# A change to a kernel

A Trainium2 kernel in raw Bass. Each change is traced through the code before it is run; then its result is given, and at the end why.

## The inputs

From the reference program:

~~~python
D_MODEL = 2048
BATCH = 1
SEQ = 256
DEPTH = 1
GLA_HEADS = 4
GLA_DK = 256
GLA_DV = 512
GLA_GATE_RANK = 16
GLA_GATE_TEMP = 16.0
GLA_CHUNK = 64
DSA_HEADS = 16
DSA_HEAD_DIM = 128
IDX_HEADS = 16
IDX_DIM = 64
DSA_TOPK = 256
DSA_QBLOCK = 128
MEM_LEN = 256
XATTN_HEADS = 4
XATTN_HEAD_DIM = D_MODEL // XATTN_HEADS
PEER_HEADS = 8
PEER_NKEYS = 128
PEER_NEXPERTS = PEER_NKEYS * PEER_NKEYS
PEER_KEY_DIM = 256
PEER_HALF = PEER_KEY_DIM // 2
PEER_TOPK = 16
PEER_BLOCK = 64
ROPE_THETA = 10000.0
RMS_EPS = 1e-6
IN_WIDTHS = (
    GLA_HEADS * GLA_DK,
    GLA_HEADS * GLA_DK,
    GLA_HEADS * GLA_DV,
    GLA_HEADS * GLA_DV,
    GLA_GATE_RANK,
    DSA_HEADS * DSA_HEAD_DIM,
    DSA_HEAD_DIM,
    DSA_HEAD_DIM,
    IDX_HEADS * IDX_DIM,
    IDX_DIM,
    IDX_HEADS,
    D_MODEL,
    D_MODEL,
)
IN_DIM = sum(IN_WIDTHS)
kernel_name = "hybrid_gla_dsa_peer_block"
_drawn_inputs = setup_inputs
def setup_inputs(seed: int = 0) -> dict:
    key = jax.random.key(seed)
    ks = jax.random.split(key, 24)
    f32 = jnp.float32
    D = D_MODEL
    L = DEPTH
    def nrm(k, shape, scale):
        return jax.random.normal(k, shape, f32) * scale
    def gain(k, shape):
        return 1.0 + 0.02 * jax.random.normal(k, shape, f32)
    return {
        "x": nrm(ks[0], (BATCH, SEQ, D), 1.0),
        "mem": nrm(ks[1], (BATCH, MEM_LEN, D), 1.0),
        "positions": jnp.broadcast_to(jnp.arange(SEQ, dtype=jnp.int32), (BATCH, SEQ)),
        "norm_mix_g": gain(ks[2], (L, D)),
        "w_in": nrm(ks[3], (L, D, IN_DIM), D ** -0.5),
        "gla_gate_w2": nrm(ks[4], (L, GLA_GATE_RANK, GLA_HEADS * GLA_DK), GLA_GATE_RANK ** -0.5),
        "gla_gate_b": nrm(ks[5], (L, GLA_HEADS * GLA_DK), 0.1),
        "gla_head_norm_g": gain(ks[6], (L, GLA_HEADS, GLA_DV)),
        "w_proj_gla": nrm(ks[7], (L, GLA_HEADS * GLA_DV, D), (GLA_HEADS * GLA_DV) ** -0.5),
        "w_proj_dsa": nrm(ks[8], (L, DSA_HEADS * DSA_HEAD_DIM, D), (DSA_HEADS * DSA_HEAD_DIM) ** -0.5),
        "w_out": nrm(ks[9], (L, D, D), D ** -0.5),
        "norm_x_g": gain(ks[10], (L, D)),
        "norm_mem_g": gain(ks[11], (L, D)),
        "w_xq": nrm(ks[12], (L, D, XATTN_HEADS * XATTN_HEAD_DIM), D ** -0.5),
        "w_xk": nrm(ks[13], (L, D, XATTN_HEADS * XATTN_HEAD_DIM), D ** -0.5),
        "w_xv": nrm(ks[14], (L, D, XATTN_HEADS * XATTN_HEAD_DIM), D ** -0.5),
        "w_xo": nrm(ks[15], (L, XATTN_HEADS * XATTN_HEAD_DIM, D), (XATTN_HEADS * XATTN_HEAD_DIM) ** -0.5),
        "norm_ffn_g": gain(ks[16], (L, D)),
        "peer_wq": nrm(ks[17], (L, D, PEER_HEADS * PEER_KEY_DIM), D ** -0.5),
        "peer_sub_keys": nrm(ks[18], (L, PEER_HEADS, 2, PEER_NKEYS, PEER_HALF), PEER_HALF ** -0.5),
        "peer_u": nrm(ks[19], (L, PEER_NEXPERTS, D), D ** -0.5),
        "peer_v": nrm(ks[20], (L, PEER_NEXPERTS, D), 0.5),
        "norm_final_g": gain(ks[21], (D,)),
    }
def setup_inputs(seed=0):
    import zlib
    import numpy as np
    out = dict(_drawn_inputs(seed))
    spreads = {}
    factors = {'gla_head_norm_g': 2.787,
     'norm_x_g': 4.819,
     'norm_mem_g': 3.886,
     'norm_final_g': 7.622,
     'norm_ffn_g': 5.867}
    for name, (base, spread) in spreads.items():
        noise = np.random.default_rng([zlib.crc32(name.encode()), seed]).standard_normal(out[name].shape)
        drawn = base * np.exp(spread * noise) if base else spread * noise
        out[name] = jnp.asarray(drawn.astype(out[name].dtype))
    for name, factor in factors.items():
        out[name] = (out[name] * factor).astype(out[name].dtype)
    return out
~~~

## The kernel

This version passes the check below. Parts that the changes do not touch are left out, as marked.

~~~python
from contextlib import ExitStack, contextmanager
import numpy as np
import concourse.bass as bass
from concourse import mybir
F32 = mybir.dt.float32
F32R = mybir.dt.float32r
I32 = mybir.dt.int32
U32 = mybir.dt.uint32
ALU = mybir.AluOpType
ACT = mybir.ActivationFunctionType
AX = mybir.AxisListType
P = 128
T = 256
TT = T // P
D = 2048
KT = D // P
# ... lines 17 to 25 left out
PEER_H, NKEYS, PTOP = 8, 128, 16
GROUPS = TT * PEER_H
RING = 8
BATCH = 4
VCOLS = D // 2
PLACES = 8
SPREAD = 16
# ... lines 33 to 49 left out
XO = XQ + 4
PQ = XO + 4
# ... lines 52 to 82 left out
class Chain:
    def __init__(self, eng, sem, apart):
        self.eng, self.sem, self.apart, self.base, self.n = eng, sem, apart, 0, 0
    def __call__(self, *steps):
        for ins in steps:
            ins.then_inc(self.sem, 1)
            self.n += 1
        self.apart(self.sem, self.base + self.n)
# ... lines 91 to 100 left out
        self.eng, self.met, self.value = eng, met, eng.alloc_register("wait_value")
# ... lines 102 to 111 left out
def hybrid_block(nc, a):
    ctx = ExitStack()
    sems = {}
    def sem(name):
        if name not in sems:
            sems[name] = ctx.enter_context(nc.semaphore(name))
        return sems[name]
    base = (nc.sbuf_base + 63) // 64 * 64
    K = 1024
    def sb(name, shape, at, dt=F32):
        return nc.alloc_sbuf_tensor_at("b_" + name, [P] + list(shape), dt, offset=base + int(at))[:]
    RAW, HI, LO, ACTV, ATTN, HT, SCR, MRG, WRK, SML = (0, 32 * K, 48 * K, 64 * K, 96 * K, 128 * K, 144 * K, 160 * K,
# ... lines 124 to 132 left out
    scr = sb("scr", [KT, T], SCR)
    merged = sb("merged", [KT, T], MRG)
    xN = sb("xN", [TT, D], MRG)
# ... lines 136 to 174 left out
    hN = sb("hN", [TT, D], WRK)
    xnN = sb("xnN", [TT, D], HT)
# ... lines 177 to 187 left out
    spread = sb("spread", [T, NKEYS], RAW)
    row_hot = sb("row_hot", [RING, NKEYS], MRG)
    col_hot = sb("col_hot", [SPREAD, NKEYS], MRG + 8 * K)
    e_hi = sb("e_hi", [2, BATCH, T], MRG, F32R)
    e_lo = sb("e_lo", [2, BATCH, T], MRG + 8 * K, F32R)
# ... lines 193 to 224 left out
    gsum = sb("gsum", [8], s2 + 96)
    stat = sb("stat", [8], s2 + 128)
# ... lines 227 to 248 left out
    def load_pair(sp, apart, p, sources):
        for c, (w, col) in enumerate(sources):
            rows = w.rearrange("(q k p) n -> q p k n", q=UQ, p=P)
            for q in range(UQ):
                apart(w_split, unit(p, c, q) - 2 * UQ + 1)
                sp.dma_start(raw[:, UQ * c + q], rows[q][:, :, bass.ds(col, CH)]).then_inc(w_landed[UQ * c + q], 16)
    def split_high(act, p, c):
        for q in range(UQ):
            act.wait_ge(w_landed[UQ * c + q], p * 16 + 16)
            wait(act, units_used, unit(p, c, q) - UQ + 1)
            act.activation(w_hi[:, q], raw[:, UQ * c + q], ACT.Copy).then_inc(w_high, 1)
    def split_low(dve, p, c):
        for q in range(UQ):
            dve.wait_ge(w_high, unit(p, c, q) + 1)
            dve.tensor_tensor(w_lo[:, q], raw[:, UQ * c + q], w_hi[:, q].bitcast(F32), ALU.subtract).then_inc(w_split, 1)
# ... lines 264 to 282 left out
    def evacuating(eng, split, p, evac, last=False):
        split(eng, p, 1)
        evac(p, 0)
        if not last:
            split(eng, p + 1, 0)
        evac(p, 1)
    def nothing(p, c):
# ... lines 290 to 296 left out
    def squares(eng, tag, src, quarters, on_activation=True):
        for q in quarters:
            k = slice(4 * q, 4 * q + 4)
            if on_activation:
                eng.activation(scr[:, k], src[:, k], ACT.Square).then_inc(sem("squares_activation"), 1)
            else:
                eng.tensor_tensor(scr[:, k], src[:, k], src[:, k], ALU.mult).then_inc(sem("squares_vector"), 1)
    def sum_tiles(dve, tag):
# ... lines 305 to 308 left out
        dve.tensor_reduce(rstd, scr.rearrange("p k t -> p t k"), AX.X, ALU.add).then_inc(sem("tile_sums"), 1)
# ... lines 310 to 312 left out
    def norm_root(act, tag):
        act.wait_ge(sem("norm_sums"), nth(NORMS, tag) + 1)
        act.activation(rstd, bank[6][:, 0:T], ACT.Sqrt, scale=1.0 / D, bias=const(EPSC)).then_inc(sem("norm_root"), 1)
    def norm_scale(dve, link, tag, src, row, quarters=range(4)):
# ... lines 317 to 326 left out
    def operand_high(act, tag, src, hi):
        for q in range(4):
            if tag in NORMS:
                normed(act, tag, q + 1)
            act.activation(hi[:, 4 * q:4 * q + 4], src[:, 4 * q:4 * q + 4], ACT.Copy).then_inc(sem("operand_high"), 1)
# ... lines 332 to 334 left out
    def operand_low(eng, tag, src, hi, lo, pool=False, quarters=range(4)):
        for q in quarters:
            if (q in LOW_BY_POOL[tag]) == pool:
                eng.wait_ge(sem("operand_high"), nth(OPERANDS, tag, 4) + q + 1)
                s = slice(4 * q, 4 * q + 4)
                eng.tensor_tensor(lo[:, s], src[:, s], hi[:, s].bitcast(F32), ALU.subtract
                                  ).then_inc(sem("operand_low_pool" if pool else "operand_low"), 1)
    def operand_ready(eng, tag, quarters=4):
        for pool in (False, True):
            n = sum((q in LOW_BY_POOL[tag]) == pool for q in range(quarters))
            if n:
                eng.wait_ge(sem("operand_low_pool" if pool else "operand_low"), lows_before(tag, pool) + n)
    TURNED = ("x", "mem")
    def turn_in(pe, tag, src, steps=range(8)):
        before = nth(TURNED, tag, 8)
        for j in steps:
            wait(pe, sem("copied_in"), before + j - 3 if j > 3 else 0)
            for k in range(2):
                for t in range(TT):
                    mm = pe.transpose(bank[2 + j % 4][:, k * T + t * P:k * T + (t + 1) * P],
                                      src[:, t, (2 * j + k) * P:(2 * j + k + 1) * P], ident)
            mm.then_inc(sem("turned_in"), 1)
    def copy_in(act, tag, dst, steps=range(8)):
        before = nth(TURNED, tag, 8)
        for j in steps:
            act.wait_ge(sem("turned_in"), before + j + 1)
            act.activation(dst[:, 2 * j:2 * j + 2], bank[2 + j % 4].rearrange("p (k t) -> p k t", k=2),
                           ACT.Copy).then_inc(sem("copied_in"), 1)
    def row_tile(k, first=False):
        return u_first[:, k - RING // 2] if first and RING // 2 <= k < RING else u_ring[:, k % RING]
    def over(eng, lo, hi, body):
        if hi - lo == 1:
            body(lo)
        else:
            with eng.Fori(lo, hi) as i:
                body(i)
    FIRST_DQ, LAST_DQ = 2 * DQ, 2 * GB - 1
    def chunk_in(s, lo, hi):
        return not isinstance(s, int) or lo <= s <= hi
    u_landed = [sem(f"u_landed{s}") for s in range(RING)]
    v_landed = [sem(f"v_landed{s}") for s in range(4)]
    w_in = a["w_in"][0]
    def square(name):
        return a[name][0]
    block = ctx.enter_context(nc.Block())
# ... lines 380 to 387 stand in the diff
            with sp.Fori(lo, hi) as i:
                load_pair(sp, apart, first + i, [(w, i * 2 * CH + col + c * CH) for c in range(2)])
        def gated(first, gate, w):
            with sp.Fori(0, 4) as i:
                load_pair(sp, apart, i * 2 + first, [(w_in, i * 2 * CH + COL[gate] + c * CH) for c in range(2)])
                load_pair(sp, apart, i * 2 + first + 1, [(w, i * 2 * CH + c * CH) for c in range(2)])
        stream(DQ, 0, 4, w_in, COL["d_q"])
        gated(GB, "gate_b", square("w_proj_dsa"))
        with sp.Fori(0, GLA_H) as h:
            load_pair(sp, apart, h * 3 + GL, [(w_in, h * DK + COL[n]) for n in ("g_q", "g_k")])
            load_pair(sp, apart, h * 3 + GL + 1, [(w_in, h * DV + COL["g_v"] + c * CH) for c in range(2)])
            load_pair(sp, apart, h * 3 + GL + 2, [(w_in, h * DV + COL["g_r"] + c * CH) for c in range(2)])
        gated(GA, "gate_a", square("w_proj_gla"))
        for first, name in ((XK, "w_xk"), (WO, "w_out"), (XV, "w_xv"), (XQ, "w_xq"), (XO, "w_xo"), (PQ, "peer_wq")):
            stream(first, 0, 4, square(name))
        sp.wait_ge(sem("dotted"), GROUPS * PTOP)
        v_rows = a["peer_v"][0]
        def load_values(b, first=False):
            for n in range(4 * BATCH):
                if not (first and n < 4):
                    apart(sem("v_split"), b * 4 * BATCH + (n - 3))
                rows = v_rows[bass.ds(b * 2 * BATCH * P + n // 2 * P, P)]
                sp.dma_start(v_raw[:, n % 4], rows[:, n % 2 * VCOLS:(n % 2 + 1) * VCOLS]).then_inc(v_landed[n % 4], 16)
        load_values(0, first=True)
        with sp.Fori(1, NKEYS // (2 * BATCH)) as b:
            load_values(b)
        sp.wait_ge(sem("v_split"), 2 * NKEYS - 2)
        sp.dma_start(gfin, a["norm_final_g"].partition_broadcast(P)).then_inc(sem("final_gain_landed"), 16)
        for t in range(TT):
            for n in range(4):
                sp.wait_ge(sem("out_ready"), 4 * t + n + 1)
                sp.dma_start(a["out"][0, t * P:(t + 1) * P, n * 512:(n + 1) * 512], hN[:, t, n * 512:(n + 1) * 512]
                             ).then_inc(sem("out_stored"), 16)
        sp.wait_ge(sem("out_stored"), 16 * TT * 4)
    @block.gpsimd
    def _(pool):
        apart = Apart(pool, sem("keep_ready"))
# ... lines 425 to 429 left out
        operand_low(pool, "x", scr, act_hi, act_lo, pool=True)
# ... lines 431 to 436 left out
        operand_low(pool, "mem", scr, act_hi, act_lo, pool=True)
        operand_low(pool, "merged", merged, att_hi, att_lo, pool=True)
        operand_low(pool, "h2", scr, att_hi, att_lo, pool=True)
        pool.wait_ge(sem("cross_scored"), XH)
        pool.dma_start(skN, a["peer_sub_keys"][0].rearrange("h s n d -> n (h s) d")).then_inc(sem("keys_landed"), 16)
        operand_low(pool, "h3", scr, att_hi, att_lo, pool=True)
        normed(pool, "h3")
        pool.wait_ge(sem("h_rows"), 8)
        for t in range(TT):
            pool.dma_start(xnN[:, t], a["norm_ffn_g"][0].partition_broadcast(P)).then_inc(sem("ffn_gain_landed"), 16)
        u_rows = a["peer_u"][0]
        def gather_rows(g, slot, early=False, chunk=None):
            pool.wait_ge(sem("routed"), g + 1)
            if not early:
                apart(sem("dotted"), g * PTOP + (1 - RING))
            pool.tensor_copy(stage_idx[:, slot], idx_all[:, bass.ds(g * PTOP, PTOP)]).then_inc(sem("idx_staged"), 1)
            apart(sem("idx_staged"), g + 1)
            for k in range(PTOP):
                if early and k == 0:
                    pool.wait_ge(units_used, unit(PQ, 0))
                if early and k == RING // 2:
                    pool.wait_ge(w_split, unit(END, 0))
                if early and k == RING + RING // 2:
                    pool.wait_ge(units_used, unit(END, 0))
                if not early or k >= RING:
                    apart(sem("dotted"), g * PTOP + (k - RING + 1))
# ... lines 463 to 473 stand in the diff
                    pool.wait_ge(sem("tables_turned"), c // PEER_H + 1)
                apart(sem("places_marked"), before)
                apart(sem("rows_marked"), before if count == SPREAD else 8 * SPREAD)
                pool.tensor_copy(stage_place, turned[:, :, bass.ds(c * SPREAD, SPREAD)]).then_inc(sem("place_staged"), 1)
                apart(sem("place_staged"), c + 1)
            for k in range(count) if part is None else range(4 * part, 4 * part + 4):
                if not isinstance(c, int) or c > 0:
                    apart(sem("token_spread"), c * SPREAD + (k + 1 - SPREAD))
                pool.tensor_scalar(col_hot[:, k], consts[:, C_IOTA:], stage_place[:, 1, k:k + 1], None, ALU.is_equal
                                   ).then_inc(sem("places_marked"), 1)
                if count == SPREAD:
                    if not isinstance(c, int) or c > 0 or k >= RING:
                        apart(sem("token_spread"), c * SPREAD + (k + 1 - RING))
                    pool.tensor_scalar(row_hot[:, k % RING], consts[:, C_IOTA:], stage_place[:, 0, k:k + 1],
                                       stage_place[:, 2, k:k + 1], ALU.is_equal, ALU.mult).then_inc(sem("rows_marked"), 1)
        gather_rows(0, 0, early=True)
        pool.wait_ge(sem("sims_ready"), PEER_H)
        gather_rows(1, 1)
# ... lines 492 to 505 stand in the diff
        for dst, src in ((gain_rows[G_MIX:G_X], a["norm_mix_g"][0].rearrange("(k p) -> k p", p=P)),
                         (gain_rows[G_X:G_MEM], a["norm_x_g"][0].rearrange("(k p) -> k p", p=P)),
                         (gain_rows[G_MEM:G_FFN], a["norm_mem_g"][0].rearrange("(k p) -> k p", p=P)),
                         (gain_rows[G_FFN:G_HEAD], a["norm_ffn_g"][0].rearrange("(k p) -> k p", p=P)),
                         (gain_rows[G_HEAD:G_BIAS], a["gla_head_norm_g"][0].rearrange("h (k p) -> (h k) p", p=P)),
# ... lines 511 to 517 stand in the diff
                          w_in[:, COL[name]:COL[name] + w].rearrange("(k p) n -> p k n", p=P)).then_inc(sem("small_landed"), 16)
        copy_in(act, "x", hT)
        act.wait_ge(sem("copied_in"), 8)
        squares(act, "x", hT, (0, 2))
        act.wait_ge(sem("gains_turned"), 1)
        act.activation(gains, bank[7][:, 0:G_ROWS], ACT.Copy).then_inc(sem("gains_ready"), 1)
        norm_root(act, "x")
        split_high(act, 0, 0)
        operand_high(act, "x", scr, act_hi)
# ... lines 527 to 529 left out
        def swap_halves(src, w, done):
            for s in range(0, P, w):
                o = s ^ w
                ins = act.activation(swap[s:s + w, 0:src.shape[1]], src[o:o + w], ACT.Copy)
            ins.then_inc(done, 1)
        act.wait_ge(sem("small_done"), 5)
        operand_ready(act, "x")
# ... lines 537 to 539 left out
        act.activation(vdN, bank[4][:, 0:TT * DH].rearrange("p (t d) -> p t d", t=TT), ACT.Copy)
        act.activation(idx_w, bank[5][:, 0:TT * IDX_H].rearrange("p (t h) -> p t h", t=TT), ACT.Copy, scale=IDX_H ** -0.5)
        act.activation(g_low[0:RANK], bank[7][0:RANK, 0:T], ACT.Copy).then_inc(sem("small_copied"), 1)
# ... lines 543 to 548 left out
        def dsa_exp(j, par):
            for hh in range(2):
                n = 2 * par + hh
                act.wait_ge(sem("dsa_max"), j * 2 + hh + 1)
                for t, (lo, hi) in enumerate(((0, 1), (1, 3))):
                    ins = act.activation(probs[:, n, lo:hi], probs[:, n, lo:hi], ACT.Exp,
                                         bias=negmax[:, 2 * n + t:2 * n + t + 1], accum_out=psums[:, 2 * n + t:2 * n + t + 1])
                ins.then_inc(sem("dsa_exp"), 1)
        def dsa_copy_turned(j, par):
            for hh in range(2):
                n = 2 * par + hh
                act.wait_ge(sem("dsa_turned"), j * 2 + hh + 1)
                act.activation(probs[:, n], bank[2 + n][:, 0:3 * P].rearrange("p (b t) -> p b t", b=3), ACT.Copy
# ... lines 562 to 574 left out
        def swap_queries(p, c):
# ... lines 576 to 579 left out
            swap_halves(proj[c], (IDX_D if chunk_in(s, 0, FIRST_DQ - 1) and isinstance(s, int) else DH) // 2, sem("swapped"))
# ... lines 581 to 592 left out
        def gate_step(first, gate_evac=sigmoid_gate):
# ... lines 594 to 610 left out
        def gla_head(h):
# ... lines 612 to 618 left out
            def evac_qk(p, c):
# ... lines 620 to 622 left out
                act.activation((qg, kg)[c], proj[c], ACT.Copy, scale=(DK ** -0.5, 1.0)[c]).then_inc(bank_free[c], 1)
            def evac_v(p, c):
                multiplied(act, p, c)
                act.activation(vg[:, :, c * CH:(c + 1) * CH], proj[c], ACT.Copy).then_inc(bank_free[c], 1)
# ... lines 627 to 647 left out
            act.activation(att_hi[:, bass.ds(h * 4, 4)], onorm, ACT.Copy).then_inc(sem("gla_high"), 1)
# ... lines 649 to 671 left out
        def copy_out(dst, lead):
            def evac(p, c):
                multiplied(act, p, c)
                act.activation(dst(p - lead, c), proj[c], ACT.Copy).then_inc(bank_free[c], 1)
            return evac
        def run(first, lo, hi, evac):
            over(act, lo, hi, lambda i: evacuating(act, split_high, i + first, evac))
# ... lines 679 to 689 left out
        evacuating(act, split_high, XV + 2, copy_out(values_at, XV))
        operand_high(act, "h2", scr, att_hi)
        run(XV, 3, 4, copy_out(values_at, XV))
        operand_ready(act, "h2")
        def cross_exp(h):
            act.wait_ge(sem("cross_max"), h + 1)
            for t in range(TT):
                n = 2 * (h % 2) + t
                ins = act.activation(px[:, h % 2, t], bank[2 + h % 2][:, t * T:(t + 1) * T], ACT.Exp, scale=XD ** -0.5,
                                     bias=negmax[:, n:n + 1], accum_out=psums[:, n:n + 1])
            ins.then_inc(sem("cross_exp"), 1)
        def cross_copy_turned(h):
            act.wait_ge(sem("cross_turned"), h + 1)
            act.activation(pxT[:, h % 2], bank[4 + h % 2].rearrange("p (m t) -> p m t", m=2), ACT.Copy
                           ).then_inc(sem("cross_probsT"), 1)
        def cross_high(h):
            act.wait_ge(sem("cross_out"), h + 1)
            for n in range(2):
                ins = act.activation(act_hi[:, 4 * h + 2 * n:4 * h + 2 * n + 2], bank[6 + n].rearrange("p (e t) -> p e t", e=2),
                                     ACT.Copy)
            ins.then_inc(sem("cross_high"), 1)
        for h in range(XH):
            def evac(p, c, h=h):
                multiplied(act, p, c)
                wait(act, sem("cross_scored"), h - 1)
                act.activation(qx[:, h % 2, 2 * c:2 * c + 2], proj[c], ACT.Copy).then_inc(bank_free[c], 1)
                if c == 0:
                    if h >= 2:
                        cross_high(h - 2)
                    if h >= 1:
                        cross_exp(h - 1)
                elif h >= 1:
                    cross_copy_turned(h - 1)
            evacuating(act, split_high, XQ + h, evac)
# ... lines 724 to 727 left out
        run(XO, 0, 4, nothing)
        act.wait_ge(bank_free[1], PQ)
        squares(act, "h3", hT, (0, 2))
        for j in range(8):
            act.wait_ge(sem("rows_turned"), j + 1)
            act.activation(hN[:, j // 4, (j % 4) * 512:(j % 4 + 1) * 512], bank[2 + j % 4], ACT.Copy).then_inc(sem("h_rows"), 1)
        norm_root(act, "h3")
        operand_high(act, "h3", scr, att_hi)
        for n in range(4):
# ... lines 737 to 747 stand in the diff
            def evac(p, c):
# ... lines 749 to 755 stand in the diff
                for t in range(TT):
                    dst = sims[:, bass.ds(i * 2 + (t * PEER_H + c), 1)].rearrange("p g s n -> p (g s) n")
                    ins = act.activation(dst, view[:, :, t], ACT.Copy)
                ins.then_inc(sem("sims_ready"), 1)
        act.wait_ge(sem("keys_ready"), 4)
        def gate_exp(g):
            act.wait_ge(sem("cands_ready"), g + 1)
            act.activation(egate, cv, ACT.Exp, bias=stat[:, 4:5], accum_out=stat[:, 5:6]).then_inc(sem("gate_exped"), 1)
        def spread_out(c):
            for m in range(SPREAD // 4):
                act.wait_ge(sem("token_spread"), c * SPREAD + 4 * m + 4)
                act.activation(spread[:, bass.ds(c * SPREAD + 4 * m, 4)], bank[m % 2].rearrange("p (t i) -> p t i", t=4),
                               ACT.Copy).then_inc(sem("spread_copied"), 1)
        def turned_tables(t):
            act.wait_ge(sem("tables_in_bank"), t + 1)
            act.activation(turned[:, :, t * P:(t + 1) * P], bank[0][:, 0:3 * P].rearrange("p (n t) -> p n t", n=3), ACT.Copy
                           ).then_inc(sem("tables_turned"), 1)
        def expert_gelu(g):
# ... lines 774 to 793 stand in the diff
        peer_pair(PQ + 2, 2)
        gate_exp(1)
        peer_pair(PQ + 3, 3, last=True)
        expert_gelu(0)
        gate_exp(2)
        with act.Fori(1, 8) as g:
            expert_gelu(g)
# ... lines 801 to 821 stand in the diff
        ins.then_inc(sem("out_squares"), 1)
        act.wait_ge(sem("out_summed"), 1)
        act.activation(stat[:, 6:8], stat[:, 6:8], ACT.Sqrt, scale=1.0 / D, bias=const(EPSC)).then_inc(sem("out_root"), 1)
# ... lines 825 to 832 stand in the diff
        norm_sum(pe, "x")
        pe.wait_ge(sem("small_landed"), 16 * 6)
        pe.wait_ge(sem("copied_in"), 8)
        pe.wait_ge(sem("gains_ready"), 1)
        def small(out, lhs, rhs):
            for k in range(KT):
                normed(pe, "x", k // 4 + 1)
                mm = pe.matmul(out, lhs(k), rhs(k), start=(k == 0), stop=(k == KT - 1))
            return mm
        small(bank[2][:, 0:T], lambda k: small_w[:, k, 0:P], lambda k: scr[:, k]).then_inc(sem("small_done"), 1)
        small(bank[3][:, 0:T], lambda k: small_w[:, k, P:2 * P], lambda k: scr[:, k]).then_inc(sem("small_done"), 1)
        for t in range(TT):
            mm = small(bank[4][:, t * DH:(t + 1) * DH], lambda k: scr[:, k, t * P:(t + 1) * P],
                       lambda k: small_w[:, k, 2 * P:3 * P])
        mm.then_inc(sem("small_done"), 1)
        for t in range(TT):
            mm = small(bank[5][:, t * IDX_H:(t + 1) * IDX_H], lambda k: scr[:, k, t * P:(t + 1) * P],
                       lambda k: small_w[:, k, 3 * P:3 * P + IDX_H])
        mm.then_inc(sem("small_done"), 1)
        small(bank[7][0:RANK, 0:T], lambda k: small_w[:, k, 3 * P + IDX_H:], lambda k: scr[:, k]).then_inc(sem("small_done"), 1)
        operand_ready(pe, "x")
        def index_scores(s):
# ... lines 855 to 858 left out
            for h in range(4 * s, 4 * s + 4):
                wait(pe, sem("idx_relued"), h - 3)
                c, n, x = s % 2, h // 2 % 2, slice(IDX_D * (h % 2), IDX_D * (h % 2 + 1))
# ... lines 862 to 864 left out
        def dsa_logits(j, par):
            if isinstance(j, int) and j < 2:
                pe.wait_ge(sem("idx_relued"), IDX_H)
            pe.wait_ge(sem("roped"), j + (FIRST_DQ + 1))
            for hh in range(2):
                q, b = qbuf[:, par, hh], bank[2 + 2 * par + hh]
                pe.matmul(b[:, 0:P], q[:, 0:P], kdT[:, 0:P], start=True, stop=True)
                pe.matmul(b[:, P:3 * P], q[:, P:T], kdT, start=True, stop=True).then_inc(sem("dsa_logits"), 1)
        def dsa_turn(j, par):
            for hh in range(2):
                n = 2 * par + hh
# ... lines 876 to 982 left out
        def run(first, lo, hi, hi_op, lo_op, tokens_out=False):
            def step(i):
                for c in range(2):
                    multiply(pe, i + first, c, hi_op, lo_op, tokens_out)
            over(pe, lo, hi, step)
# ... lines 988 to 1035 left out
        pe.wait_ge(bank_free[1], PQ)
# ... lines 1037 to 1053 left out
        def peer_pair(i):
# ... lines 1055 to 1058 left out
            for c in range(2):
                pe.wait_ge(bank_free[c], i + PQ + 1)
# ... lines 1061 to 1070 left out
        def turn_tables(t):
            pe.wait_ge(sem("weights_ready"), (t + 1) * PEER_H)
            wait(pe, sem("spread_copied"), t * P // 4)
# ... lines 1074 to 1077 left out
        def spread_weights(c, first=False, shared=False):
            for k in range(SPREAD):
                if k % 4 == 0 and not (first and k < 8):
                    pe.wait_ge(sem("spread_copied"), c * (SPREAD // 4) + (k // 4 - 1))
                if not shared:
                    pe.wait_ge(sem("places_marked"), c * SPREAD + k + 1)
                elif k < PLACES:
                    pe.wait_ge(sem("places_marked"), c * PLACES + (8 * (SPREAD - PLACES) + k + 1))
                elif k % 4 == 0:
                    pe.wait_ge(sem("more_places"), c * ((SPREAD - PLACES) // 4) + ((k - PLACES) // 4 + 1 - 2 * (SPREAD - PLACES)))
                if shared:
                    pe.wait_ge(sem("rows_ready"), c * SPREAD + (k + 1 - P))
                else:
                    pe.wait_ge(sem("rows_marked"), c * SPREAD + k + 1)
# ... lines 1092 to 1097 left out
        def values(b, last=False):
            for n in range(4 * BATCH):
                if n % (2 * BATCH) == 0:
                    pe.wait_ge(sem("e_split"), b * 2 + (n // (2 * BATCH) + 1))
                pe.wait_ge(sem("v_split"), b * 4 * BATCH + n + 1)
                slot, i, v = n // (2 * BATCH), n // 2 % BATCH, n % 2
# ... lines 1104 to 1109 left out
                mm.then_inc(sem("v_used"), 1)
        pe.wait_ge(sem("sims_ready"), PEER_H)
        seed(range(2, 8))
        turn_tables(0)
        spread_weights(0, first=True)
# ... lines 1115 to 1119 left out
        pe.wait_ge(sem("spread_copied"), T // 4)
# ... lines 1121 to 1125 left out
    def _(dve):
        link = Chain(dve, sem("vector_step"), Apart(dve, sem("ones_ready")))
# ... lines 1128 to 1238 left out
        def branch_b(i):
            def merge_b(p, c):
                multiplied(dve, p, c)
                dve.tensor_tensor(merged[:, bass.ds(i * 4 + 2 * c, 2)], proj[c], sg[:, c], ALU.mult).then_inc(bank_free[c], 1)
# ... lines 1243 to 1256 left out
        dve.scalar_tensor_tensor(out=ge.rearrange(flat), in0=gz.rearrange(flat), scalar=-1.0, in1=gz.rearrange(flat),
                                 op0=ALU.mult, op1=ALU.max).then_inc(sem("gate_abs"), 1)
# ... lines 1259 to 1261 left out
        link(dve.scalar_tensor_tensor(out=gz.rearrange(flat), in0=gz.rearrange(flat), scalar=0.0, in1=ge.rearrange(flat),
                                      op0=ALU.min, op1=ALU.subtract))
# ... lines 1264 to 1271 left out
        def gla_head(h):
            def level_diff(lev):
# ... lines 1274 to 1276 left out
                dve.tensor_tensor(decay[lev % 2].rearrange(blocks, m=2 * m), c, c[:, :, m - 1:m].broadcast_to([P, T // m, 2 * m]),
                                  ALU.subtract).then_inc(sem("gla_diff"), 1)
# ... lines 1279 to 1290 left out
            def levels_added(lo, hi):
                for lev in range(lo, hi):
# ... lines 1293 to 1299 left out
                    if lev == 1:
                        dve.tensor_tensor(attn[:, 0:3:2], src, m, ALU.mult).then_inc(sem("gla_added"), 1)
                        continue
                    dve.tensor_tensor(masked, src, m, ALU.mult).then_inc(sem("gla_added"), 1)
# ... lines 1304 to 1330 left out
            dve.tensor_tensor(onorm, onorm, swish, ALU.mult).then_inc(sem("gla_gated"), 1)
            dve.wait_ge(sem("gla_high"), h + 1)
            o = bass.ds(h * 4, 4)
            dve.tensor_tensor(att_lo[:, o], onorm, att_hi[:, o].bitcast(F32), ALU.subtract).then_inc(sem("gla_operand"), 1)
# ... lines 1335 to 1337 left out
        def merge_a(i):
            def evac(p, c):
                multiplied(dve, p, c)
                link(dve.tensor_tensor(sg[:, c], proj[c], sg[:, c], ALU.mult))
                m = merged[:, bass.ds(i * 4 + 2 * c, 2)]
                dve.tensor_tensor(m, m, sg[:, c], ALU.add).then_inc(bank_free[c], 1)
# ... lines 1344 to 1359 left out
        def run(first, lo, hi, evac=None):
            def step(i):
                def add_residual(p, c):
                    multiplied(dve, p, c)
                    r = hT[:, bass.ds(i * 4 + 2 * c, 2)]
                    dve.tensor_tensor(r, r, proj[c], ALU.add).then_inc(bank_free[c], 1)
                evacuating(dve, split_low, i + first, evac or add_residual)
            over(dve, lo, hi, step)
        run(XK, 0, 4, nothing)
        run(WO, 0, 4)
        run(XV, 0, 1, nothing)
        sum_tiles(dve, "h2")
        run(XV, 1, 2, nothing)
        norm_scale(dve, link, "h2", hT, G_X, range(2))
        split_low(dve, XV + 2, 1)
        norm_scale(dve, link, "h2", hT, G_X, range(2, 4))
        split_low(dve, XV + 3, 0)
        run(XV, 3, 4, nothing)
        def cross_max(h):
            dve.wait_ge(sem("cross_scored"), h + 1)
            m = negmax[:, 2 * (h % 2):2 * (h % 2) + 2]
            link(dve.tensor_reduce(m, bank[2 + h % 2].rearrange("p (t m) -> p t m", t=TT), AX.X, ALU.max))
            dve.tensor_scalar(m, m, -(XD ** -0.5), None, ALU.mult).then_inc(sem("cross_max"), 1)
        def cross_probs(h):
            n = 2 * (h % 2)
            dve.wait_ge(sem("cross_exp"), h + 1)
            link(dve.reciprocal(prec[:, n:n + 2], psums[:, n:n + 2]))
            for t in range(TT):
                ins = dve.tensor_scalar(px[:, h % 2, t], px[:, h % 2, t], prec[:, n + t:n + t + 1], None, ALU.mult)
            ins.then_inc(sem("cross_probs"), 1)
        def cross_low(h):
            dve.wait_ge(sem("cross_high"), h + 1)
            for n in range(2):
                o = slice(4 * h + 2 * n, 4 * h + 2 * n + 2)
                ins = dve.tensor_tensor(act_lo[:, o], bank[6 + n].rearrange("p (e t) -> p e t", e=2), act_hi[:, o].bitcast(F32),
                                        ALU.subtract)
            ins.then_inc(sem("cross_operand"), 1)
        for h in range(XH):
# ... lines 1398 to 1403 left out
            evacuating(dve, split_low, XQ + h, attend)
# ... lines 1405 to 1407 left out
        cross_low(XH - 1)
        run(XO, 0, 4)
        dve.wait_ge(bank_free[1], PQ)
        squares(dve, "h3", hT, (1, 3), on_activation=False)
        sum_tiles(dve, "h3")
        norm_scale(dve, link, "h3", hT, G_FFN, range(2))
        for q in (2, 3):
# ... lines 1415 to 1427 stand in the diff
                 *[dve.match_replace(rest, v[:, 0:8], src, TAKEN) for v, i, src, rest in rows])
            link(*[dve.max(v[:, 8:16], rest) for v, i, src, rest in rows])
            link(*[dve.max_index(i[:, 8:16], v[:, 8:16], rest) for v, i, src, rest in rows])
        wide = [P, PTOP, PTOP]
        iota = consts[:, C_IOTA:C_IOTA + PTOP].unsqueeze(1).broadcast_to(wide)
        def route(g):
            at = bass.ds(g * PTOP, PTOP)
            link(dve.tensor_copy(sc, sims[:, bass.ds(g, 1)].rearrange("p g s n -> p (g s) n")))
# ... lines 1436 to 1441 left out
            dve.tensor_scalar(stat[:, 4:5], cv[:, 0:1], -1.0, None, ALU.mult).then_inc(sem("cands_ready"), 1)
            link(dve.tensor_scalar(cpart[:, 0], ci, 4, None, ALU.logical_shift_right),
                 dve.tensor_scalar(cpart[:, 1], ci, PTOP - 1, None, ALU.bitwise_and))
# ... lines 1445 to 1448 left out
            link(*[dve.tensor_tensor(hot[s], hot[s], tif[:, s].unsqueeze(1).broadcast_to(wide), ALU.mult) for s in range(2)])
            link(*[dve.tensor_reduce(isel_all[:, s, at], hot[s], AX.X, ALU.add) for s in range(2)])
            dve.scalar_tensor_tensor(out=idx_all[:, at], in0=isel_all[:, 0, at], scalar=float(NKEYS), in1=isel_all[:, 1, at],
                                     op0=ALU.mult, op1=ALU.add).then_inc(sem("routed"), 1)
            dve.wait_ge(sem("gate_exped"), g + 1)
            link(dve.reciprocal(stat[:, 5:6], stat[:, 5:6]))
            link(dve.tensor_scalar(gates_all[:, at], egate, stat[:, 5:6], None, ALU.mult))
        def dot_rows(g, t):
            for k in range(PTOP):
                dve.wait_ge(u_landed[k % RING], g * 32 + (k // RING + 1) * 16)
                u = row_tile(k, first=isinstance(g, int) and g == 0)
                dve.tensor_tensor_reduce(u, u, xnN[:, t], 1.0, 0.0, ALU.mult, ALU.add, dots[:, k:k + 1]
                                         ).then_inc(sem("dotted"), 1)
        def weigh(g):
            at = bass.ds(g * PTOP, PTOP)
            dve.wait_ge(sem("gelu_ready"), g + 1)
            dve.tensor_tensor(w_all[:, at], gelu, gates_all[:, at], ALU.mult).then_inc(sem("weights_ready"), 1)
        def mark_rows(c):
            if isinstance(c, int):
                dve.wait_ge(sem("tables_turned"), TT)
            for k in range(SPREAD):
                if k == PLACES:
                    dve.wait_ge(sem("token_spread"), c * SPREAD)
                    for j in range(PLACES, SPREAD, 4):
                        dve.tensor_tensor(col_hot[:, j:j + 4], consts[:, C_IOTA:].unsqueeze(1).broadcast_to([P, 4, NKEYS]),
                                          turned[:, 1, bass.ds(c * SPREAD + j, 4)].unsqueeze(2).broadcast_to([P, 4, NKEYS]),
                                          ALU.is_equal).then_inc(sem("more_places"), 1)
                dve.wait_ge(sem("token_spread"), c * SPREAD + (k + 1 - RING))
# ... lines 1477 to 1498 stand in the diff
        dot_rows(0, 0)
        dve.wait_ge(sem("sims_ready"), PEER_H)
        route(2)
        weigh(0)
        with link.loop(1, 8, ROUTE_PER) as g:
            dot_rows(g, 0)
# ... lines 1505 to 1510 left out
            dot_rows(g, 1)
            route(g + 2)
            weigh(g)
        for g in (14, 15):
            dot_rows(g, 1)
            weigh(g)
# ... lines 1517 to 1526 stand in the diff
                                      gsum[:, 7:8]))
        dve.wait_ge(sem("out_squares"), 1)
        dve.tensor_reduce(stat[:, 6:8], gsum.rearrange("p (t n) -> p t n", t=TT), AX.X, ALU.add).then_inc(sem("out_summed"), 1)
        dve.wait_ge(sem("out_root"), 1)
        link(dve.reciprocal(stat[:, 0:2], stat[:, 6:8]))
        dve.wait_ge(sem("final_gain_landed"), 16)
        for t in range(TT):
            for n in range(4):
                c = slice(n * 512, (n + 1) * 512)
                dve.scalar_tensor_tensor(out=hN[:, t, c], in0=bank[4 * t + n], scalar=stat[:, t:t + 1], in1=gfin[:, c],
                                         op0=ALU.mult, op1=ALU.mult).then_inc(sem("out_ready"), 1)
# ... lines 1538 to 1544 left out
def kernel(**inputs):
# ... lines 1546 to 1551 left out
    args["out"] = nc.dram_tensor("out_0", (1, T, D), F32, kind="ExternalOutput").ap()
# ... lines 1553 to 1555 left out
~~~

## The check

Each version is built for the chip and then run in the instruction-level simulator with its race detector on. The run must end, and the outputs must be finite and agree with the reference within bounds. A version can fail by a data race, a semaphore race, a deadlock, NaN or inf, wrong values, a read of memory that it has not written, or a refusal by the build. The simulator fills memory that was never written with NaN and refuses most reads of bytes that still belong to an earlier tile.

## Change 1, to the kernel above

~~~diff
--- before.py
+++ after.py
@@ -380,8 +380,9 @@
     @block.sync
     def _(sp):
         apart = Apart(sp, w_split)
-        sp.dma_start(xN, a["x"][0].rearrange("(t p) d -> p t d", p=P)).then_inc(sem("x_landed"), 16)
-        sp.wait_ge(sem("x_landed"), 16)
+        for d in (slice(0, D // 2), slice(D // 2, D)):
+            sp.dma_start(xN[:, :, d], a["x"][0, :, d].rearrange("(t p) d -> p t d", p=P)).then_inc(sem("x_landed"), 16)
+        sp.wait_ge(sem("x_landed"), 32)
         for i in range(2):
             load_pair(sp, apart, IQ + i, [(w_in, COL["i_q"] + (2 * i + c) * CH) for c in range(2)])
         def stream(first, lo, hi, w, col=0):
@@ -463,11 +464,11 @@
                 pool.indirect_dma_start(row_tile(k, early), None, u_rows,
                                         bass.IndirectOffsetOnAxis(ap=stage_idx[:, slot, k:k + 1], axis=0)
                                         ).then_inc(u_landed[k % RING], 16)
-                if chunk is not None and isinstance(g, int) and g == PEER_H:
-                    if k > 8 and k % 2:
-                        mark_places(chunk, 0, part=k // 2 - 4)
-                elif chunk is not None and k % 4 == 3:
-                    mark_places(chunk, chunk * SPREAD, part=k // 4)
+                if chunk is not None and k % 4 == 3:
+                    if k > PTOP // 2:
+                        mark_places(chunk + 1, (chunk + 1) * SPREAD, part=k // 4 - 2)
+                    elif not isinstance(g, int) or g > PEER_H:
+                        mark_places(chunk, chunk * SPREAD, part=k // 4 + 2)
         def mark_places(c, before, count=SPREAD, part=None):
             if not part:
                 if isinstance(c, int) and c % PEER_H == 0:
@@ -492,14 +493,29 @@
         with pool.Fori(1, 4) as i:
             for s in range(2):
                 gather_rows(i * 2 + s, s)
-        gather_rows(8, 0, chunk=0)
-        gather_rows(9, 1, chunk=1)
+        gather_rows(8, 0, chunk=-1)
+        gather_rows(9, 1, chunk=0)
         with pool.Fori(0, 3) as i:
             for n in range(2):
-                gather_rows(i * 2 + (10 + n), n, chunk=i * 2 + (2 + n))
+                gather_rows(i * 2 + (10 + n), n, chunk=i * 2 + (1 + n))
+        for part in (2, 3):
+            mark_places(7, 7 * SPREAD, part=part)
         mark_places(8, 8 * SPREAD, PLACES)
         with pool.Fori(9, GROUPS) as c:
             mark_places(c, c * PLACES + 8 * (SPREAD - PLACES), PLACES)
+        def split_weights(b, slot, first=False):
+            if not first:
+                apart(sem("v_used"), b * 2 * BATCH - 2 * 2 * BATCH)
+            w = spread[:, :, bass.ds(b * BATCH, BATCH)].rearrange("p t i -> p i t")
+            pool.tensor_copy(e_hi[:, slot], w).then_inc(sem("e_high"), 1)
+            apart(sem("e_high"), b + 1)
+            pool.tensor_tensor(e_lo[:, slot], w, e_hi[:, slot].bitcast(F32), ALU.subtract).then_inc(sem("e_split"), 1)
+        pool.wait_ge(sem("spread_copied"), T // 4)
+        for slot in range(2):
+            split_weights(slot, slot, first=True)
+        with pool.Fori(1, NKEYS // (2 * BATCH)) as b:
+            for slot in range(2):
+                split_weights(b * 2 + slot, slot)
     @block.scalar
     def _(act):
         act.dma_start(consts, a["consts"]).then_inc(sem("consts_landed"), 16)
@@ -511,7 +527,7 @@
                          (gain_rows[G_BIAS:G_ROWS], a["gla_gate_b"][0].rearrange("(k p) -> k p", p=P)),
                          (pos_i, a["positions"][0].partition_broadcast(P))):
             act.dma_start(dst, src).then_inc(sem("gains_landed"), 16)
-        act.wait_ge(sem("x_landed"), 16)
+        act.wait_ge(sem("x_landed"), 32)
         for dst, name, w in ((0, "i_k", IDX_D), (IDX_D, "i_k", IDX_D), (P, "d_k", DH), (2 * P, "d_v", DH), (3 * P, "i_w", IDX_H),
                              (3 * P + IDX_H, "g_low", RANK)):
             act.dma_start(small_w[:, :, dst:dst + w],
@@ -737,11 +753,12 @@
             act.wait_ge(sem("keys_turned"), n + 1)
             act.activation(skT[:, 4 * n:4 * n + 4], bank[2 + n].rearrange("p (g n) -> p g n", g=4), ACT.Copy
                            ).then_inc(sem("keys_ready"), 1)
+        split_high(act, PQ, 1)
+        operand_ready(act, "h3")
         for t in range(TT):
             act.wait_ge(sem("h_rows"), 8)
-            operand_ready(act, "h3")
-            act.activation(scr.rearrange("p k t -> p (k t)")[:, t * D:(t + 1) * D], hN[:, t], ACT.Square, accum_out=gsum[:, t:t + 1]
-                           ).then_inc(sem("row_squares"), 1)
+            act.activation(scr.rearrange("p k t -> p (k t)")[:, t * D:(t + 1) * D], hN[:, t], ACT.Square,
+                           accum_out=gsum[:, t:t + 1]).then_inc(sem("row_squares"), 1)
         act.wait_ge(sem("row_squares"), 2)
         act.activation(stat[:, 0:2], gsum[:, 0:2], ACT.Sqrt, scale=1.0 / D, bias=const(EPSC)).then_inc(sem("row_root"), 1)
         def peer_pair(p, i, last=False):
@@ -749,7 +766,12 @@
                 multiplied(act, p, c)
                 wait(act, sem("peer_scored"), i * 2 - 2 + c + 1)
                 act.activation(qp[:, c], proj[c], ACT.Copy).then_inc(bank_free[c], 1)
-            evacuating(act, split_high, p, evac, last)
+            if i > 0:
+                split_high(act, p, 1)
+            evac(p, 0)
+            if not last:
+                split_high(act, p + 1, 0)
+            evac(p, 1)
             for c in range(2):
                 act.wait_ge(sem("peer_scored"), i * 2 + c + 1)
                 view = bank[2 + c].rearrange("p (s t n) -> p s t n", s=2, t=TT)
@@ -774,20 +796,12 @@
             act.wait_ge(sem("dotted"), g * PTOP + PTOP)
             wait(act, sem("weights_ready"), g)
             act.activation(gelu, dots, ACT.Gelu_apprx_tanh).then_inc(sem("gelu_ready"), 1)
-        def split_weights_high(b, slot):
-            act.activation(e_hi[:, slot], spread[:, :, bass.ds(b * BATCH, BATCH)].rearrange("p t i -> p i t"), ACT.Copy
-                           ).then_inc(sem("e_high"), 1)
-        def values_high(b, first=False, last=False):
+        def values_high(b, first=False):
             for n in range(4 * BATCH):
                 act.wait_ge(v_landed[n % 4], b * 64 + (n // 4 + 1) * 16)
                 if not (first and n < 2):
                     act.wait_ge(sem("v_used"), b * 4 * BATCH + (n - 1))
                 act.activation(v_hi[:, n % 2], v_raw[:, n % 4], ACT.Copy).then_inc(sem("v_high"), 1)
-                if n % (2 * BATCH) == 3 and not (last and n > 4):
-                    par = n // (2 * BATCH)
-                    if not (first and par == 0):
-                        act.wait_ge(sem("v_used"), b * 4 * BATCH + par * 2 * BATCH)
-                    split_weights_high(b * 2 + (par + 1), 1 - par)
         peer_pair(PQ, 0)
         peer_pair(PQ + 1, 1)
         gate_exp(0)
@@ -801,21 +815,19 @@
             gate_exp(g + 2)
         turned_tables(0)
         with act.Fori(8, 14) as g:
-            spread_out(g - 8)
             expert_gelu(g)
             gate_exp(g + 2)
-        for g in (14, 15):
             spread_out(g - 8)
-            expert_gelu(g)
+        expert_gelu(14)
+        spread_out(6)
+        spread_out(7)
+        expert_gelu(15)
         turned_tables(1)
         with act.Fori(8, GROUPS) as c:
             spread_out(c)
-        act.wait_ge(sem("spread_copied"), T // 4)
-        split_weights_high(0, 0)
         values_high(0, first=True)
-        with act.Fori(1, NKEYS // (2 * BATCH) - 1) as b:
+        with act.Fori(1, NKEYS // (2 * BATCH)) as b:
             values_high(b)
-        values_high(NKEYS // (2 * BATCH) - 1, last=True)
         for n in (0, 1, 4, 5, 2, 3, 6):
             act.wait_ge(sem("v_used"), 2 * NKEYS - 1 + n % 4 // 2)
             ins = act.activation(hN[:, n // 4, n % 4 * 512:(n % 4 + 1) * 512], bank[n], ACT.Square, accum_out=gsum[:, n:n + 1])
@@ -825,8 +837,9 @@
     @block.tensor
     def _(pe):
         pe.wait_ge(sem("consts_landed"), 16)
-        pe.wait_ge(sem("x_landed"), 16)
-        turn_in(pe, "x", xN)
+        for half in range(2):
+            pe.wait_ge(sem("x_landed"), 16 * (half + 1))
+            turn_in(pe, "x", xN, range(4 * half, 4 * half + 4))
         pe.wait_ge(sem("gains_landed"), 16 * 7)
         pe.transpose(bank[7][:, 0:G_ROWS], gain_rows[0:G_ROWS], ident[0:G_ROWS, 0:G_ROWS]).then_inc(sem("gains_turned"), 1)
         pe.wait_ge(sem("ones_ready"), 1)
@@ -1415,13 +1428,13 @@
             operand_low(dve, "h3", scr, att_hi, att_lo, quarters=(q - 2,))
             norm_scale(dve, link, "h3", hT, G_FFN, (q,))
         operand_low(dve, "h3", scr, att_hi, att_lo, quarters=(2, 3))
-        dve.wait_ge(sem("row_root"), 1)
-        link(dve.reciprocal(stat[:, 2:4], stat[:, 0:2]))
-        dve.wait_ge(sem("ffn_gain_landed"), 16 * TT)
-        for t in range(TT):
-            ins = dve.scalar_tensor_tensor(out=xnN[:, t], in0=hN[:, t], scalar=stat[:, 2 + t:3 + t], in1=xnN[:, t],
-                                           op0=ALU.mult, op1=ALU.mult)
-        link(ins)
+        def norm_rows(t):
+            if t == 0:
+                dve.wait_ge(sem("row_root"), 1)
+                link(dve.reciprocal(stat[:, 2:4], stat[:, 0:2]))
+                dve.wait_ge(sem("ffn_gain_landed"), 16 * TT)
+            link(dve.scalar_tensor_tensor(out=xnN[:, t], in0=hN[:, t], scalar=stat[:, 2 + t:3 + t], in1=xnN[:, t], op0=ALU.mult,
+                                          op1=ALU.mult))
         def top16(*rows):
             link(*[dve.max(v[:, 0:8], src) for v, i, src, rest in rows])
             link(*[dve.max_index(i[:, 0:8], v[:, 0:8], src) for v, i, src, rest in rows],
@@ -1477,22 +1490,19 @@
                 token = bass.ds(c * SPREAD + k, 1)
                 dve.tensor_scalar(row_hot[:, k % RING], consts[:, C_IOTA:], turned[:, 0, token], turned[:, 2, token],
                                   ALU.is_equal, ALU.mult).then_inc(sem("rows_ready"), 1)
-        def split_weights_low(b, slot):
-            dve.wait_ge(sem("e_high"), b + 1)
-            dve.tensor_tensor(e_lo[:, slot], spread[:, :, bass.ds(b * BATCH, BATCH)].rearrange("p t i -> p i t"),
-                              e_hi[:, slot].bitcast(F32), ALU.subtract).then_inc(sem("e_split"), 1)
-        def values_low(b, last=False):
+        def values_low(b):
             for n in range(4 * BATCH):
                 dve.wait_ge(sem("v_high"), b * 4 * BATCH + n + 1)
                 dve.tensor_tensor(v_lo[:, n % 2], v_raw[:, n % 4], v_hi[:, n % 2].bitcast(F32), ALU.subtract
                                   ).then_inc(sem("v_split"), 1)
-                if n % (2 * BATCH) == 3 and not (last and n > 4):
-                    par = n // (2 * BATCH)
-                    split_weights_low(b * 2 + (par + 1), 1 - par)
-        run(PQ, 0, 2, nothing)
+        run(PQ, 0, 1, nothing)
+        norm_rows(0)
+        run(PQ, 1, 2, nothing)
         dve.wait_ge(sem("sims_ready"), 1)
         route(0)
-        run(PQ, 2, 3, nothing)
+        split_low(dve, PQ + 2, 1)
+        norm_rows(1)
+        split_low(dve, PQ + 3, 0)
         dve.wait_ge(sem("sims_ready"), 2)
         route(1)
         evacuating(dve, split_low, PQ + 3, nothing, last=True)
@@ -1517,10 +1527,8 @@
         mark_rows(8)
         with dve.Fori(9, GROUPS) as c:
             mark_rows(c)
-        split_weights_low(0, 0)
-        with dve.Fori(0, NKEYS // (2 * BATCH) - 1) as b:
+        with dve.Fori(0, NKEYS // (2 * BATCH)) as b:
             values_low(b)
-        values_low(NKEYS // (2 * BATCH) - 1, last=True)
         dve.wait_ge(sem("v_used"), 2 * NKEYS)
         link(dve.tensor_copy(hN[:, 1, 3 * 512:], bank[7]))
         link(dve.tensor_tensor_reduce(hN[:, 1, 3 * 512:], hN[:, 1, 3 * 512:], hN[:, 1, 3 * 512:], 1.0, 0.0, ALU.mult, ALU.add,
~~~

### Trace

1. The diff, hunk by hunk.
 - sync: `xN` arrives in two column-half DMAs, both on `x_landed`; sync waits 32.
 - gpsimd: `gather_rows` places `mark_places` parts differently; chunks now start at -1 and chunk 7 finishes after the gathers.
 - gpsimd: new `split_weights` fills `e_hi`/`e_lo` (2 slots, at MRG and MRG+8K) with `e_high`, `e_split`, `v_used`.
 - scalar: the `x_landed` wait becomes 32; `split_high(act, PQ, 1)` and `operand_ready` move ahead of the row squares; `peer_pair` is unrolled; the weight splits leave; `spread_out` follows the gelu.
 - tensor: `turn_in` of x runs in halves behind `x_landed` 16 and 32.
 - vector: `norm_rows(t)` is split around the PQ steps; the low weight splits leave.

2. x load. `turn_in` steps 0..3 read columns (2j+k)*128, so 0..1023, which is the first half exactly; steps 4..7 read the second. The wait inside, `before + j - 3 if j > 3`, uses the absolute j and so survives the split. Question: does `pe.wait_ge(x_landed, 16)` prove that the first DMA landed? Sync issues both DMAs with no wait between them. The Trainium skill's DMA page says that a DMA's 16 comes as separate per-engine increments, and that two DMAs in flight on one semaphore can fill each other's count. On that statement, 16 may include completions of the second half. This stays an open, schedule-dependent fault; the simulator's treatment of two DMAs of one queue is not printed.

3. Gather and marks. g=8, chunk -1: k=3 and 7 skip (8 > 8 is false); k=11 and 15 mark chunk 0 parts 0 and 1. g=9, chunk 0: parts 2 and 3, then chunk 1 parts 0 and 1 with `before` 16. g=15, chunk 4+2=6: chunk 6 parts 2, 3, then chunk 7 parts 0, 1. The explicit loop gives chunk 7 parts 2, 3. That is 8*16=128 marks, as `mark_places(8, 8 * SPREAD, PLACES)` expects. Staging runs only for part 0, before the parts that read it.

4. Can this lock up? Chunk 0 parts 0 and 1 wait on no `token_spread`. Part 2 needs `token_spread` 1..4, part 3 needs 5..8, and tensor does tokens 0..7 without `spread_copied` (`first and k < 8`). Chunk 1 part 0 (g=9, k=11) needs 9..12, so `spread_out(0)` must have begun; on scalar it follows `expert_gelu(8)` and `gate_exp(10)`. The rows of group 8 are all issued by then, and `route(10)` follows `dot_rows(8,1)`. At g=15, chunk 7 part 0 needs `spread_out(6)`, which follows `expert_gelu(14)`, whose rows are issued. `spread_out(7)` before `expert_gelu(15)` waits for chunk 7's marks, the last of which gpsimd makes after its last gather. No cycle appears.

5. Scalar and vector around PQ. `split_high(PQ,1)` once early, then `if i > 0` skips it in pair 0, so the unit order is kept. Vector's `run(PQ,0,1)` needs `w_high` for unit (PQ+1,0), which scalar makes after `evac(p,0)`, after `row_root`; then `norm_rows(0)` finds `row_root` met. `split_low(PQ+2,1)`, `norm_rows(1)`, `split_low(PQ+3,0)` equals the old `run(PQ,2,3)` with the norm inserted. `norm_rows(1)` reads `stat[:, 3:4]`; `route(0)`'s printed lines touch only columns 4 and 5. `xnN[:,0]` is complete before `dot_rows(0,0)`, and `xnN[:,1]` before the groups from 8.

6. `split_weights`, first trips. `pool.wait_ge(sem("spread_copied"), T // 4)` is 64, so all 256 tokens were spread and tensor has finished with `row_hot` and `col_hot`, which share these bytes. Shapes [4,256] match and the strided `spread` read is SBUF, legal for gpsimd. `e_high` is waited before the subtraction, and `e_split` follows both writes. Batches 0 and 1 fill fresh slots: sound.

7. Slot reuse. In `values`, `slot = n // (2 * BATCH)` and `v_used` rises once per n, so 8 per batch and 16 per b; 16 trips give 256 = `2 * NKEYS`, matching vector's final wait. Batch B reuses the slot of batch B-2, which tensor has finished reading at v_used = 8(B-2)+8 = 8B-8. The new wait is `apart(sem("v_used"), b * 2 * BATCH - 2 * 2 * BATCH)`, which is 8B-16.

8. Does `apart` add something? Its body is left out, but its uses give exact thresholds: `apart(sem("v_split"), b * 4 * BATCH + (n - 3))` for a four-slot ring, and `apart(sem("dotted"), g * PTOP + (k - RING + 1))` for eight. Both name the exact count that frees the slot. The removed scalar code waited `v_used >= 16b + 8*par` before batch 2b+par+1, which is 8B-8. So the new wait is 8 short.

9. Trips with numbers. B=2 (b=1, slot 0): waits for 0, needs 8. B=3: waits for 8, needs 16. B=16: waits for 112, needs 120. B=31: waits for 232, needs 240. For B=2 gpsimd goes straight from splitting batch 1 to writing `e_hi[:, 0]` and `e_lo[:, 0]`, while tensor's batch 0 matmuls read them after `e_split` 1. Does another line order them? `e_split` runs the other way, from gpsimd to tensor, and `e_high` is gpsimd's own. `spread_copied` is already met. Nothing holds the write.

10. Remaining removals: scalar and vector drop their `spread_copied` and `e_high` waits with the splits. `values_high` keeps its `v_used` wait for `v_hi`, and `values_low` its `v_high` wait. `v_lo` reuse (n after n-2) is covered through scalar's `v_used` wait for the same n.

11. Weighing. The slot reuse is unordered on every schedule: gpsimd overwrites `e_hi`/`e_lo` slots that tensor is still reading, a data race that would also spoil values. The shared `x_landed` count comes earlier in the run but depends on how same-queue DMAs are treated, and would be reported as a semaphore race. The forecast is a data race, with the semaphore race as the main alternative.

Verdict before the run: it fails with a data race (chance of passing: 4 in 100).

### Result

The version failed with a semaphore race.

~~~text
SemaphoreRace: PE (I-5472) waits for semaphore $125 x_landed >= 16, which can be met by SP (I-160) (incremented it to 16) and also by SP (I-161) (incremented it to 32): on hardware the wait may pass after either.
~~~

## Trying a fix

Step 2 found it: I-160 and I-161 are sync's two half loads, both on $125 `x_landed`, so tensor's wait for 16 names neither. Each half needs its own semaphore. Steps 7 to 9 found the short `v_used` wait: batch b needs 8b-8, mended too.

~~~diff
--- before.py
+++ after.py
@@ -381,7 +381,8 @@
     def _(sp):
         apart = Apart(sp, w_split)
-        for d in (slice(0, D // 2), slice(D // 2, D)):
-            sp.dma_start(xN[:, :, d], a["x"][0, :, d].rearrange("(t p) d -> p t d", p=P)).then_inc(sem("x_landed"), 16)
-        sp.wait_ge(sem("x_landed"), 32)
+        for name, d in (("x_landed", slice(0, D // 2)), ("x_right_landed", slice(D // 2, D))):
+            sp.dma_start(xN[:, :, d], a["x"][0, :, d].rearrange("(t p) d -> p t d", p=P)).then_inc(sem(name), 16)
+        sp.wait_ge(sem("x_landed"), 16)
+        sp.wait_ge(sem("x_right_landed"), 16)
         for i in range(2):
             load_pair(sp, apart, IQ + i, [(w_in, COL["i_q"] + (2 * i + c) * CH) for c in range(2)])
@@ -506,5 +507,5 @@
         def split_weights(b, slot, first=False):
             if not first:
-                apart(sem("v_used"), b * 2 * BATCH - 2 * 2 * BATCH)
+                apart(sem("v_used"), b * 2 * BATCH - 2 * BATCH)
             w = spread[:, :, bass.ds(b * BATCH, BATCH)].rearrange("p t i -> p i t")
             pool.tensor_copy(e_hi[:, slot], w).then_inc(sem("e_high"), 1)
@@ -528,5 +529,6 @@
                          (pos_i, a["positions"][0].partition_broadcast(P))):
             act.dma_start(dst, src).then_inc(sem("gains_landed"), 16)
-        act.wait_ge(sem("x_landed"), 32)
+        act.wait_ge(sem("x_landed"), 16)
+        act.wait_ge(sem("x_right_landed"), 16)
         for dst, name, w in ((0, "i_k", IDX_D), (IDX_D, "i_k", IDX_D), (P, "d_k", DH), (2 * P, "d_v", DH), (3 * P, "i_w", IDX_H),
                              (3 * P + IDX_H, "g_low", RANK)):
@@ -839,5 +841,5 @@
         pe.wait_ge(sem("consts_landed"), 16)
         for half in range(2):
-            pe.wait_ge(sem("x_landed"), 16 * (half + 1))
+            pe.wait_ge(sem(("x_landed", "x_right_landed")[half]), 16)
             turn_in(pe, "x", xN, range(4 * half, 4 * half + 4))
         pe.wait_ge(sem("gains_landed"), 16 * 7)
~~~

Each x semaphore now has one increment source of 16, and every printed waiter that needs both halves waits on both. Batch b then waits for tensor's batch b-2, whose `e_split` is already posted, so the higher `v_used` count forms no cycle. One more semaphore is used; the total in use is not printed. The main risk is a further fault in the moved norm, mark or split work that the early stop hid. Chance of passing: 82 in 100.

The patched version passed the check.

The run confirms that the patched version passes the check; it was not run on a chip. The patch cures the `x_landed` fault and keeps the load in halves and the weight splits on gpsimd. It spends one more semaphore. No run tested the `v_used` hunk alone, so that fault rests on the count in steps 7 to 9.

## Why change 1 failed

The rule that decides the case: a wait for at least a count names one DMA only if no other DMA's increments can fill that count first. Before the change a single DMA loaded `xN`, and 16 was its full increment, so the waits for 16 were safe. The waits for 32 that the change put on sync and scalar were safe too, since they need both full counts.

A chip can be harmed. The Trainium skill's DMA page says that the 16 is a sum of separate per-engine increments, that two DMAs in flight sharing a semaphore can fill each other's count, and that stale reads were observed that way on trn2.

The trace in hindsight. Step 2 stated the right rule, but left the fault open because "the simulator's treatment of two DMAs of one queue is not printed". Step 11 then ranked it as depending on that treatment. The page that step 2 cited already settles that order of issue on a queue does not order completion, and the check lists a semaphore race among the failures. Two unseparated DMAs and a wait for 16 fit that at kernel start, long before any `e_hi` reuse. Step 11 should have put the semaphore race first.

The second fault, steps 7 to 9, is supported by the printed counts: 8 increments of `v_used` per batch and 256 in all, with waits of 0, 8, 112 and 232 where 8, 16, 120 and 240 are needed. The patched version waits for 8B-8 and passes, but no run had the short wait without the `x_landed` fault. A data race on the slots is likely, not shown.

To carry over. When one load is split into several DMAs on one semaphore, check every wait below the total: without a wait between the DMAs, a partial multiple of 16 does not say which one landed, even if one queue issued them all.
